# A change to a kernel

A Trainium2 kernel in raw Bass. Each change is traced through the code before it is run; then its result is given, and at the end why.

## The inputs

From the reference program:

~~~python
D_MODEL = 1024
BATCH = 1
SEQ = 512
DEPTH = 2
A_HEADS = 8
A_HEAD_DIM = 64
IDX_HEADS = 8
IDX_DIM = 64
TOPK_MAX = 256
B_HEADS = 8
Q_RANK = 256
KV_RANK = 128
NOPE_DIM = 64
ROPE_DIM = 32
V_DIM = 64
ROPE_THETA = 10000.0
NUM_BUCKETS = 32
MAX_DISTANCE = 128
D_FF = 2816
CONV_WIDTH = 3
Q_BLOCK = 128
LN_EPS = 1e-5
RMS_EPS = 1e-6
DEEPNORM_ALPHA = (2 * DEPTH) ** 0.25
DEEPNORM_BETA = (8 * DEPTH) ** -0.25
A_WIDTH = A_HEADS * A_HEAD_DIM
B_WIDTH = B_HEADS * V_DIM
SPLIT_SIZES = (A_WIDTH, A_WIDTH, A_WIDTH, IDX_HEADS * IDX_DIM, IDX_DIM, IDX_HEADS,
               Q_RANK, KV_RANK, ROPE_DIM, D_MODEL, D_MODEL)
IN_WIDTH = sum(SPLIT_SIZES)
CHUNK = 64
N_A_LAYERS = DEPTH // 2
N_B_LAYERS = DEPTH - N_A_LAYERS
RET_HEADS = 8
RET_QK_DIM = D_MODEL // RET_HEADS
RET_V_DIM = 2 * RET_QK_DIM
RET_QK_WIDTH = RET_HEADS * RET_QK_DIM
RET_WIDTH = RET_HEADS * RET_V_DIM
RET_IN_WIDTH = 2 * RET_QK_WIDTH + 2 * RET_WIDTH
DIFF_HEADS = 8
DIFF_V_DIM = 2 * DIFF_HEAD_DIM
EPS = 1e-6
def setup_inputs(seed=0):
    out = dict(first_inputs(seed))
    for name, value in second_inputs(seed + 1).items():
        if name != "x":
            out[name + "_2"] = value
    return out
def setup_inputs(seed=0):
    import zlib
    import numpy as np
    out = dict(_drawn_inputs(seed))
    spreads = {}
    factors = {'rel_bias': 8.0,
     'b_ada': 4.835,
     'q_norm_g': 8.0,
     'kv_norm_g': 8.0,
     'conv_b': 8.0,
     'kv_norm_2': 3.154,
     'lam_q2_2': 25.488,
     'lam_k2_2': 200.0,
     'sub_norm_b_2': 119.314,
     'lam_k1_2': 4.104}
    for name, (base, spread) in spreads.items():
        noise = np.random.default_rng([zlib.crc32(name.encode()), seed]).standard_normal(out[name].shape)
        drawn = base * np.exp(spread * noise) if base else spread * noise
        out[name] = jnp.asarray(drawn.astype(out[name].dtype))
    for name, factor in factors.items():
        out[name] = (out[name] * factor).astype(out[name].dtype)
    return out
~~~

## The kernel

This version passes the check below. Parts that the changes do not touch are left out, as marked.

~~~python
import math
from contextlib import ExitStack
import numpy as np
import concourse.bass as bass
from concourse import mybir
fp32 = mybir.dt.float32
fp32r = mybir.dt.float32r
bf16 = mybir.dt.bfloat16
i32 = mybir.dt.int32
ALU = mybir.AluOpType
ACT = mybir.ActivationFunctionType
P = 128
D = 1024
S = 512
DEPTH = 2
KD = D // P
NB = S // P
H = 8
HD = 64
# ... lines 20 to 28 left out
LN_EPS, RMS_EPS = 1e-5, 1e-6
SLOT = 2048
GSLOT = 11 * P
KB = 1024
# ... lines 33 to 37 left out
SLOT2_Q, SLOT2_V, SLOT2_GATE, SLOT2_OUTA, SLOT2_K2, SLOT2_V2, SLOT2_Q2, SLOT2_G2, SLOT2_OUTB, SLOTS2 = (
    0, 8, 16, 24, 32, 36, 40, 44, 48, 52)
TILE2_Q, TILE2_V, TILE2_GATE, TILE2_OUTA, TILE2_K2, TILE2_V2, TILE2_Q2, TILE2_G2, TILE2_OUTB, TILES2 = (
# ... lines 41 to 43 left out
Q_PRE, Q_POST, Q_KVN, Q_SUB, Q_LAM, NP2 = 0, 16, 32, 40, 41, 41 + 256
C_ID, C_ONE, C_MEAN, C_TRI, C_INV, C_SGN, C_LNE, C_RMSE, C_SEL, C_HALF, C_HOT, C_THR, NC = (
# ... lines 46 to 69 left out
    for at, half in ((D_RC, 64), (D_DC, 32)):
# ... lines 71 to 74 left out
    for at, half in ((D_SW1, 64), (D_SW2, 32)):
# ... lines 76 to 83 left out
def build(nc, a):
    ctx = ExitStack()
    with ctx:
        base = -(-nc.sbuf_base // 64) * 64
        def sb(name, shape, at, dt=fp32):
            return nc.alloc_sbuf_tensor_at(name, shape, dt, offset=base + int(at))
        def sem(name):
            return ctx.enter_context(nc.semaphore(name))
# ... lines 92 to 95 left out
        h_hi = sb("h_hi", [P, KD, S], 64 * KB, fp32r)
        h_lo = sb("h_lo", [P, KD, S], 80 * KB, fp32r)
# ... lines 98 to 109 left out
        par2 = keep("par2", NP2)
# ... lines 111 to 120 left out
        ln_tok = keep("ln_tok", 16)
        fac = keep("fac", 64)
        assert at <= 109 * KB, at
        ident, ones, mean_w = ck[:, C_ID:C_ID + P], ck[:, C_ONE:C_ONE + P], ck[:, C_MEAN:C_MEAN + P]
        causal = ck[:, C_TRI:C_TRI + 512]
        ln_eps, rms_eps = ck[:, C_LNE:C_LNE + 1], ck[:, C_RMSE:C_RMSE + 1]
# ... lines 127 to 159 left out
        ht = [sb(f"ht{i}", [P, S], (187 + 2 * i) * KB) for i in range(2)]
        sq = [sb(f"sq{i}", [P, S], (191 + 2 * i) * KB) for i in range(2)]
        rstd = sb("rstd", [P, S], 195 * KB)
# ... lines 163 to 198 left out
        on = [sb(f"on{i}", [P, 256], 90 * KB + 1024 * i) for i in range(2)]
        yt = [sb(f"yt{i}", [P, 2, P], 92 * KB + 1024 * i) for i in range(2)]
        bst = sb("bst", [P, 64], 94 * KB)
# ... lines 202 to 209 stand in the diff
        xt = sb("xt", [P, NB, D], 157 * KB)
        g2 = sb("g2", [P, H, S], 173 * KB)
        EX = [sb(f"EX{i}", [P, S], (189 + 2 * i) * KB) for i in range(4)]
        PD = [sb(f"PD{i}", [P, S], (197 + 2 * i) * KB) for i in range(2)]
        O2 = [sb("O20", [P, D], 201 * KB), sb("O21", [P, D], 4 * KB)]
# ... lines 215 to 217 left out
        gain_row = sb("gain_row", [P, D], 12 * KB)
# ... lines 219 to 222 left out
        half_power, y_sq, y_var, y_inv = fac[:, 40:48], fac[:, 48:56], fac[:, 56:60], fac[:, 60:64]
        banks = [ctx.enter_context(nc.psum_tensor(f"bank{i}", [P, 512], fp32)) for i in range(8)]
# ... lines 225 to 230 left out
        tile_done = sem("tile_done")
        tile_evac = sem("tile_evac")
        half_done = sem("half_done")
# ... lines 234 to 253 left out
        h_tmp = sem("h_tmp")
        h_hid = sem("h_hid")
        h_ready = sem("h_ready")
# ... lines 257 to 293 left out
        sq_ready = sem("sq_ready")
        sq_used = sem("sq_used")
# ... lines 296 to 304 left out
        std_done = sem("std_done")
# ... lines 306 to 308 left out
        x_ready = sem("x_ready")
# ... lines 310 to 321 left out
        qk_ready = sem("qk_ready")
# ... lines 323 to 339 left out
        g2_tanh = sem("g2_tanh")
        ms_done = sem("ms_done")
        ms_ready = sem("ms_ready")
# ... lines 343 to 348 stand in the diff
        fac_ready = sem("fac_ready")
        pool_c = sem("pool_chain")
        y_squared = sem("y_squared")
# ... lines 352 to 358 left out
        def tdone(l, t):
            return TILE_PRE + l * TILES + t + 1
        def slot_no(l, m):
            return l * SLOTS + m
        def hidx(l, which):
            return 2 * l + which
# ... lines 365 to 388 left out
        BIAS_BANKS = (2, 3, 6, 7)
# ... lines 390 to 515 left out
        def _(pool):
# ... lines 517 to 522 left out
            def lo(n, cols=SLOT):
                pool.wait_ge(w_hi_done, n + 1)
                lo_parts(n % 2, cols)
            def lo_loop(first, count, cols):
                with pool.Fori(0, count // 2) as it:
                    for s in range(2):
                        pool.wait_ge(w_hi_done, it * 2 + (first + s + 1))
                        lo_parts((first + s) % 2, cols)
            def norm_sub(l, which):
# ... lines 532 to 534 left out
                for f in range(3, KD):
                    if f == KD - 1:
                        pool.wait_ge(sq_used, KD * (k + 1))
                    nc.gpsimd.tensor_tensor(x[:, f, :], x[:, f, :], ht[0][:, :], ALU.subtract).then_inc(zs_ready, 1)
# ... lines 539 to 544 left out
            for l in range(DEPTH):
# ... lines 546 to 550 left out
                for h in range(H):
                    pool.wait_ge(q_rope, H * l + h + 1)
                    nc.gpsimd.tensor_tensor(qm[64:96, h, :], q_cos[h % 2][64:96, :], q_sin[h % 2][64:96, :], ALU.add
                                            ).then_inc(q_sum, 1)
                pool.wait_ge(q_sum, H * (l + 1))
                lo_loop(n + SLOT_QK, SLOT_UP - SLOT_QK, SLOT)
                lo(n + SLOT_UP)
                norm_sub(l, 0)
                lo(n + SLOT_UP + 1)
                lo_loop(n + SLOT_UP + 2, SLOT_DOWN - SLOT_UP - 2, SLOT)
                lo_loop(n + SLOT_DOWN, SLOTS - SLOT_DOWN, GSLOT)
# ... lines 562 to 571 stand in the diff
                h, i = divmod(U, NB)
# ... lines 573 to 579 stand in the diff
                n_pool += 1
                ins.then_inc(pool_c, 1)
                pool.wait_ge(pool_c, n_pool)
            def head_factors(i):
                e0 = esum[:, 16 * i:16 * i + 16].rearrange("p (h c) -> p h c", c=2)[:, :, 0]
                pool.wait_ge(o_sq, H * (i + 1))
                chain(nc.gpsimd.tensor_tensor(fac[:, 32:40], e0, e0, ALU.mult))
                chain(nc.gpsimd.tensor_tensor(fac[:, 32:40], small[:, 8 + 8 * (i % 2):16 + 8 * (i % 2)], fac[:, 32:40], ALU.add))
                chain(nc.gpsimd.tensor_tensor(fac[:, 8 * i:8 * i + 8], fac[:, 32:40], half_power, ALU.pow))
                pool.sem_inc(fac_ready, 1)
            def out_lo(i, c):
                at = (slice(None), slice(4 * c, 4 * c + 4), slice(i * P, (i + 1) * P))
                pool.wait_ge(ry_hi, NB * H + 2 * i + c + 1)
                nc.gpsimd.tensor_tensor(yo_lo[at], yd[c][:, :].rearrange("p (j q) -> p j q", j=4),
                                        yo_hi[at].bitcast(fp32), ALU.subtract).then_inc(ry_lo, 1)
# ... lines 595 to 619 left out
            for i in range(NB):
                pool.wait_ge(y_summed, i + 1)
                nc.gpsimd.tensor_tensor(y_inv[:, i:i + 1], y_var[:, i:i + 1], half_power[:, 0:1], ALU.pow).then_inc(y_scaled, 1)
        @block.tensor
        def _(pe):
            def wait_slot(l, m):
                pe.wait_ge(w_ready, slot_no(l, m) + 1)
            def wait_bank(l, t, nbanks=4):
                pe.wait_ge(tile_evac, tdone(l, t - nbanks))
            def mm3(out, w, cols, xh, xl, first, last):
                nc.tensor.matmul(out, w[0][:, cols], xh, start=first, stop=False)
                nc.tensor.matmul(out, w[0][:, cols], xl, start=False, stop=False)
                return nc.tensor.matmul(out, w[1][:, cols], xh, start=False, stop=last)
            def split(l, m):
                r = slot_no(l, m) % 2
                return w_hi[r], w_lo[r]
# ... lines 636 to 667 left out
            def bias_unit(i, G):
                n = (i + 1) * P
                bank = banks[BIAS_BANKS[G % 4]]
# ... lines 671 to 679 left out
            def ada_slot(k):
                half, s = divmod(k, 2)
# ... lines 682 to 706 left out
            def attention(l, kind):
                A = aidx(l, kind)
                q, kk, v = (qa, ka, va) if kind == 0 else (qm, km, vm)
# ... lines 710 to 774 left out
            def stat(w, bank, src, f, first=0):
                return nc.tensor.matmul(banks[bank][:, :], w, src, start=(f == first), stop=(f == KD - 1))
# ... lines 777 to 788 left out
            def norm_stats(l, which, f):
# ... lines 790 to 794 left out
                elif f == 7:
# ... lines 796 to 801 left out
                    for b in range(NB):
                        ins = nc.tensor.matmul(banks[6][:, b * P:(b + 1) * P], ln_tok[:, 8 + b:9 + b].broadcast_to([P, P]),
                                               ident, start=True, stop=True)
# ... lines 805 to 830 left out
            for l in range(DEPTH):
# ... lines 832 to 904 left out
                for half in range(2):
# ... lines 906 to 914 left out
                    for m in range(NB):
                        for k in range(4):
                            kk = 4 * half + k
# ... lines 918 to 962 left out
                def down(f):
                    for s in range(2):
# ... lines 965 to 972 left out
                        ins.then_inc(tile_done if s else half_done, 1)
# ... lines 974 to 979 left out
            def swap_loop(l, m, t, slots, dst, swaps, matrix, which, tables):
                n = slot_no(l, m)
                def swap(j, it=0):
                    pe.wait_ge(tile_evac, it * 4 + tdone(l, t + j))
                    pe.wait_ge(qk_ready, it * 4 + (swaps + j + 1))
# ... lines 985 to 987 left out
                def turned(j, it=0):
# ... lines 989 to 991 left out
                    tile(banks[j % 4][:, :], split(l, m + j // 2), (j % 2) * D, h_hi, h_lo, KD).then_inc(tile_done, 1)
# ... lines 993 to 996 left out
                pe.wait_ge(qk_ready, swaps + 1)
                nc.tensor.matmul(banks[4][:, :], matrix, dst[:, 0, :], start=True, stop=True).then_inc(sw_done, 1)
# ... lines 999 to 1004 left out
            def values_loop(m, t, groups):
                n = slot_no(2, m)
                with pe.Fori(0, groups) as it:
                    for half in range(2):
                        w = split(2, m + half)
                        pe.wait_ge(w_ready, it * 2 + (n + half + 1))
                        for b in range(NB):
                            if half == 0:
                                pe.wait_ge(tile_evac, it * 4 + tdone(2, t + b - 4))
                            for k in range(4):
                                kk = 4 * half + k
                                ins = mm3(banks[b][:, :],
                                          (h_hi[:, kk, b * P:(b + 1) * P], h_lo[:, kk, b * P:(b + 1) * P]), slice(0, P),
                                          w[0][:, k * 512:(k + 1) * 512], w[1][:, k * 512:(k + 1) * 512],
                                          kk == 0, kk == KD - 1)
                            if half:
# ... lines 1021 to 1038 stand in the diff
            pe.wait_ge(tile_evac, tdone(2, TILE2_OUTA - 1))
            def ret_scores(h):
                for b in range(NB):
                    if h:
# ... lines 1043 to 1075 left out
            def out_a(f, it=0):
                pe.wait_ge(w_ready, it * 2 + (slot_no(2, SLOT2_OUTA + f) + 1))
                pe.wait_ge(tile_evac, it * 2 + tdone(2, TILE2_OUTA + f - 2))
                tile(banks[f % 2][:, :], split(2, SLOT2_OUTA + f % 2), 0, y_hi, y_lo, 16).then_inc(tile_done, 1)
# ... lines 1080 to 1106 stand in the diff
                if k == 0:
                    wait_slot(2, m)
                    wait_bank(2, t, 2)
                ins = mm3(banks[2 + tt % 2][:, :], split(2, m), slice((tt % 2) * D + k * P, (tt % 2) * D + (k + 1) * P),
                          h_hi[:, k, :], h_lo[:, k, :], k == 0, k == KD - 1)
# ... lines 1112 to 1115 left out
            pe.wait_ge(qk_ready, 2 + 32)
            UB = 2 * DEPTH * NU
            OUT_BANK = (3, 4, 5, 6, 0, 1, 3, 4)
            def out_step(g, k):
                i, s = g // 2, 2 * (g % 2) + k // 4
                tokens = slice(i * P, (i + 1) * P)
                if k % 4 == 0:
                    wait_slot(2, SLOT2_OUTB + s)
# ... lines 1124 to 1137 left out
            def out_turn(i, c):
                bank = 7 if i == NB - 1 and c else 2
# ... lines 1140 to 1194 left out
        def _(act):
# ... lines 1196 to 1198 left out
            def chain(ins):
                nonlocal n_act
                n_act += 1
                ins.then_inc(act_c, 1)
                act.wait_ge(act_c, n_act)
# ... lines 1204 to 1234 left out
            for i, G in BIAS_UNITS:
# ... lines 1236 to 1238 left out
                if G in (10, 18, 23, 28):
                    half = (10, 18, 23, 28).index(G)
# ... lines 1241 to 1249 left out
            def evac(l, t, out, nb=4, **how):
                act.wait_ge(tile_done, tdone(l, t))
                return A_(out, banks[t % nb][:, :], how.pop("func", ACT.Copy), **how)
# ... lines 1253 to 1256 left out
            def softmax(l, kind):
# ... lines 1258 to 1260 left out
                for t in range(NU + 8):
                    tt = ended(kind, t - 1)
                    if tt is not None:
                        act.wait_ge(tile_done, tdone(l, BESIDE_TILE[kind] + tt))
                        if kind:
                            out, scale = (qa[:, tt, :], HD ** -0.5) if tt < 4 else (ka[:, tt - 4, :], 1.0)
                            A_(out, banks[2 + tt % 2][:, :], ACT.Copy, scale=scale).then_inc(tile_evac, 1)
                        else:
                            A_(gates_b[:, tt, :], banks[3][:, :], ACT.Copy).then_inc(tile_evac, 1)
# ... lines 1270 to 1275 left out
                    if 2 <= t <= NU + 1:
# ... lines 1277 to 1282 left out
                        A_(PT[u % 2][:, 0:n], banks[6 + u % 2][:, 0:n], ACT.Copy).then_inc(pt_evac, 1)
# ... lines 1284 to 1287 left out
            def norm_tile(l, which, t, f, split_after=None):
# ... lines 1289 to 1294 left out
                for j in ((), (), (), (), (0, 1), (2, 3), (4, 5, 6), (7,))[f]:
# ... lines 1296 to 1299 left out
                    if k * KD + j >= 2:
                        act.wait_ge(sq_used, k * KD + j - 1)
                    A_(ln_sq[j % 2][:, :] if j else banks[7][:, :], x[:, j, :], ACT.Square).then_inc(sq_ready, 1)
            def norm_tail(l, which, split_after):
                k = 2 * l + which
                act.wait_ge(rest_done, k + 1)
                A_(ht[0][:, :], banks[5][:, :], ACT.Copy).then_inc(rest_ready, 1)
                act.wait_ge(var_ready, k + 1)
                A_(ln_tok[:, 4:8], ln_tok[:, 4:8], ACT.Sqrt, bias=ln_eps).then_inc(std_done, 1)
                split_hi(l, *split_after)
                act.wait_ge(gb_ready, k + 1)
                for j in range(KD):
                    act.wait_ge(zn_ready, k * KD + j + 1)
                    A_(h_hi[:, j, :], banks[2 + j % 2][:, :], ACT.Identity, bias=ln_gb[:, 8 + j:9 + j]).then_inc(h_hid, 1)
                act.wait_ge(h_hid, KD * (k + 2))
            def x_shift(k, chunks):
# ... lines 1316 to 1326 stand in the diff
                        make_h(j)
                        if j == 3:
                            split_hi(0, 1)
                for t in range(8):
                    if t < 4:
                        evac(l, t, iq[:, t, :]).then_inc(tile_evac, 1)
                    elif t == 4:
# ... lines 1334 to 1336 left out
                        A_(ik2[64:128, :], banks[0][0:64, :], ACT.Copy).then_inc(tile_evac, 1)
                    else:
                        evac(l, t, c_raw[:, t - 5, :]).then_inc(tile_evac, 1)
# ... lines 1340 to 1347 left out
                for j in range(3):
                    act.wait_ge(tile_evac, tdone(l, 5 + j))
                    A_(c_sq[j][:, :], c_raw[:, j, :], ACT.Square).then_inc(c_sqd, 1)
                for u in range(len(PAIRS) + 1):
                    tt = ended(2, u - 1)
                    if u < len(PAIRS):
                        n = (PAIRS[u][0] + 1) * P
                        for c in range(2):
                            s_ = banks[4 + 2 * (u % 2) + c][:, 0:n]
                            act.wait_ge(idx_s, NI * l + 2 * u + c + 1)
                            A_(s_, s_, ACT.Relu, scale=HD ** -0.5).then_inc(idx_relu, 1)
                    if u == 1:
                        act.wait_ge(c_ssq, 3 * l + 2)
                        A_(c_sq[0][:, :], banks[2][:, :], ACT.Sqrt, bias=rms_eps, scale=1.0 / 256).then_inc(c_stdd, 1)
                    if u == 2:
                        act.wait_ge(c_ssq, 3 * (l + 1))
                        A_(c_sq[2][:, :], banks[2][:, :], ACT.Sqrt, bias=rms_eps, scale=1.0 / 128).then_inc(c_stdd, 1)
# ... lines 1365 to 1369 left out
                    if u == 7:
                        for j in range(3):
                            act.wait_ge(c_norm, 3 * l + j + 1)
                            A_(c_hi[:, j, :], c_raw[:, j, :], ACT.Copy).then_inc(c_hid, 1)
# ... lines 1374 to 1404 left out
                for f in range(KD):
                    A_(gates_b[:, f, :], gates_b[:, f, :], ACT.Sigmoid).then_inc(sig_ready, 1)
                    if f < 4:
                        A_(h_hi[:, f, :], qa[:, f, :], ACT.Copy).then_inc(ys_hi, 1)
# ... lines 1409 to 1411 left out
                for f in range(KD + 1):
# ... lines 1413 to 1415 left out
                    if f < KD:
                        act.wait_ge(br_sum, l * KD + f + 1)
                        A_(m_hi[:, f, :], banks[f % 4][:, :], ACT.Copy).then_inc(br_hi, 1)
                        if l == 0:
                            A_(x[:, f, :], x[:, f, :], ACT.Copy, scale=ALPHA).then_inc(x_alpha, 1)
# ... lines 1421 to 1424 left out
                with act.Fori(0, KF // 2) as it:
                    for s in range(2):
# ... lines 1427 to 1441 left out
                        A_(u_hi[:, bass.ds(it * 2 + s, 1), :].rearrange("p o s -> p (o s)"), banks[4 + s][:, :], ACT.Copy
                           ).then_inc(u_hid, 1)
                for f in range(KD):
                    act.wait_ge(half_done, HALVES * l + 2 + f)
                    cols = GSLOT if f < KD - 1 else SLOT
                    split_hi(l, SLOT_DOWN + 2 * f + 2, cols)
                    if f == 0:
# ... lines 1449 to 1460 stand in the diff
                    for q in range(4):
                        act.wait_ge(tile_done, it * 4 + tdone(2, t + q))
                        A_(dst[:, bass.ds(it * 4 + q, 1), :].rearrange("p o s -> p (o s)"), banks[q][:, :], ACT.Copy
                           ).then_inc(tile_evac, 1)
                        if q % 2:
                            split_hi_loop(it, 2, m + q // 2 + 2)
            def gate_loop(m, t, slots, dst):
# ... lines 1468 to 1475 left out
            for g in range(4):
                act.wait_ge(half_done, DEPTH * HALVES + g + 1)
                split_hi(2, SLOT2_V + 2 * g + 2)
                for f in range(4 * g, 4 * g + 4) if g < 2 else ():
                    x_shift(3, (f,))
                    act.wait_ge(x_ready, KD * 3 + f + 1)
                    act.wait_ge(sq_used, KD * 2 * DEPTH + f - 1)
                    A_(sq[f % 2][:, :], x[:, f, :], ACT.Square, scale=1.0 / 32).then_inc(sq_ready, 1)
                for b in range(NB):
                    evac(2, TILE2_V + 4 * g + b, vr[:, b, 512 * g:512 * g + 512]).then_inc(tile_evac, 1)
                split_hi(2, SLOT2_V + 2 * g + 3)
            act.wait_ge(qk_ready, 2 + 16)
            gate_loop(SLOT2_GATE, TILE2_GATE, 8, gr)
            def ret_hi(U):
                h, i = divmod(U, NB)
                act.wait_ge(ry_mul, U + 1)
                A_(y_hi[:, 2 * h:2 * h + 2, i * P:(i + 1) * P], yt[U % 2][:, :, :], ACT.Copy).then_inc(ry_hi, 1)
            for U in range(NB * H):
                p = U % 2
                act.wait_ge(r_var, U + 1)
                A_(bst[:, 32 + p:33 + p], bst[:, 16 + 2 * p + 1:18 + 2 * p], ACT.Sqrt, bias=ln_tok[:, 8 + U % NB:9 + U % NB]).then_inc(r_std, 1)
# ... lines 1497 to 1501 left out
                A_(on[p][:, :], banks[p][:, 0:256], ACT.Identity, bias=bst[:, 36 + p:37 + p], scale=bst[:, 34 + p:35 + p]
                   ).then_inc(on_ready, 1)
            ret_hi(NB * H - 3)
            ret_hi(NB * H - 2)
# ... lines 1506 to 1538 stand in the diff
            UB = 2 * DEPTH * NU
            def out_square(g):
                act.wait_ge(tile_done, tdone(2, TILE2_OUTB + g))
                if g >= 2:
                    act.wait_ge(y_squared, g - 1)
                A_(rope[:, S * (g % 2):S * (g % 2) + S], banks[(3, 4, 5, 6, 0, 1, 3, 4)[g]][:, :], ACT.Square, scale=1.0 / 32,
                   accum_out=y_sq[:, g:g + 1]).then_inc(y_squared, 1)
            def out_hi(i, c):
                act.wait_ge(ry_mul, NB * H + 2 * i + c + 1)
                A_(yo_hi[:, 4 * c:4 * c + 4, i * P:(i + 1) * P],
                   yd[c][:, :].rearrange("p (j q) -> p j q", j=4), ACT.Copy).then_inc(ry_hi, 1)
            for t in range(NU + 4):
                tt = 0 if t == 0 else ended(3, t - 1)
                if tt is not None:
                    act.wait_ge(tile_done, tdone(2, TILE2_G2 + tt))
                    A_(g2[:, tt, :], banks[2 + tt % 2][:, :], ACT.Tanh, scale=0.5).then_inc(g2_tanh, 1)
# ... lines 1555 to 1563 left out
                if 2 <= t <= NU + 1:
# ... lines 1565 to 1569 left out
                    A_(PT2[u % 2][:, 0:n], banks[6 + u % 2][:, 0:n], ACT.Copy).then_inc(pt_evac, 1)
# ... lines 1571 to 1596 left out
        def _(dve):
# ... lines 1598 to 1601 left out
            def chain(ins):
                nonlocal n_dve
                n_dve += 1
                ins.then_inc(dve_c, 1)
                dve.wait_ge(dve_c, n_dve)
            def f32(ap):
                return ap.bitcast(fp32)
# ... lines 1609 to 1634 left out
            def ada_halves(number, count, late, part, bank):
                acc = banks[bank][:, :]
                with dve.Fori(0, count) as it:
                    total = ada_acc[late][:, bass.ds(it + part, 1), :].rearrange("p o s -> p (o s)")
# ... lines 1639 to 1654 left out
            def ada_step_at(number, part, s, k):
                acc, total, w = banks[3][:, :], ada_acc[0][:, part, :], ada_mid[s][:, k * 512:(k + 1) * 512]
# ... lines 1657 to 1777 left out
            def residual(l, which, t, f):
# ... lines 1779 to 1799 left out
                if f in (1, 2, 3, 5, 6):
                    total = banks[2][:, :]
# ... lines 1802 to 1866 left out
            for l in range(DEPTH):
# ... lines 1868 to 1950 left out
                for f in range(KD + 1):
                    if f < KD:
# ... lines 1953 to 1955 left out
                        V.tensor_tensor(b, b, gates_b[:, f, :], ALU.add).then_inc(br_sum, 1)
# ... lines 1957 to 1968 left out
                with dve.Fori(0, KF // 2) as it:
                    for s in range(2):
# ... lines 1971 to 1988 left out
                        V.tensor_tensor(u_lo[:, j, :].rearrange("p o s -> p (o s)"), banks[4 + s][:, :],
                                        f32(u_hi[:, j, :].rearrange("p o s -> p (o s)")), ALU.subtract).then_inc(u_ready, 1)
# ... lines 1991 to 1996 left out
                            ada_take(1, 0)
                        affine(l, 1)
                    residual(l, 1, TILE_DOWN, f)
# ... lines 2000 to 2018 stand in the diff
                with dve.Fori(0, tiles // 2) as it:
                    for q in range(2):
                        g = swaps + q
                        xq = dst[:, bass.ds(it * 2 + q, 1), :].rearrange("p o s -> p (o s)")
                        dve.wait_ge(sw_done, it * 2 + (g + 1))
                        V.tensor_tensor(rt2[q][:, :], banks[4 + q][:, :], rope[:, S:2 * S], ALU.mult).then_inc(rot, 1)
# ... lines 2025 to 2046 stand in the diff
            V.reciprocal(ln_tok[:, 4:8], ln_tok[:, 0:4]).then_inc(ms_ready, 1)
            dve.wait_ge(ms_rep, 1)
            chain(V.tensor_copy(rope[:, 0:S], banks[6][:, :]))
# ... lines 2050 to 2054 left out
            dve.wait_ge(tile_evac, tdone(2, TILE2_OUTA - 1))
# ... lines 2056 to 2076 left out
            for U in range(NB * H):
# ... lines 2078 to 2086 left out
                chain(V.reciprocal(bst[:, 34 + p:35 + p], bst[:, 32 + p:33 + p]))
                if U >= 2:
                    dve.wait_ge(on_ready, U - 1)
                V.scalar_tensor_tensor(bst[:, 36 + p:37 + p], bst[:, 16 + 2 * p:17 + 2 * p], -1.0, bst[:, 34 + p:35 + p],
                                       ALU.mult, ALU.mult).then_inc(r_inv, 1)
                if i == 1 and h + 1 < H:
                    ret_weights(h + 1)
# ... lines 2094 to 2104 stand in the diff
                lk = par2[:, Q_LAM + 128 * c + 64:Q_LAM + 128 * c + 128]
                ins = V.tensor_tensor_reduce(out=osq[:, 64 * c:64 * c + 64], in0=lq, in1=lk, scale=1.0, scalar=0.0, op0=ALU.mult,
                                             op1=ALU.add, accum_out=small[:, c:c + 1])
            ins.then_inc(lam_ready, 1)
            chain(V.tensor_scalar(small[:, 5:6], par2[:, Q_SUB:Q_SUB + 1], 0.5 * (1.0 - LAMBDA_INIT) * RMS_EPS ** -0.5, None, ALU.mult))
            dve.wait_ge(lam_exp, 1)
            chain(V.tensor_tensor(small[:, 4:5], small[:, 2:3], small[:, 3:4], ALU.subtract))
            chain(V.tensor_scalar(small[:, 4:5], small[:, 4:5], LAMBDA_INIT, -1.0, ALU.add, ALU.mult))
# ... lines 2113 to 2118 left out
            def out_gate(i, c):
# ... lines 2120 to 2122 left out
                dve.wait_ge(yt_done, 2 * DEPTH * NB + 2 * i + c + 1)
# ... lines 2124 to 2126 left out
            for t in range(NU + 3):
# ... lines 2128 to 2141 left out
                if 1 <= t <= NU:
# ... lines 2143 to 2150 left out
                    V.scalar_tensor_tensor(PD[u % 2][:, 0:n], EX[2 * (u % 2) + 1][:, 0:n], ratio,
                                           EX[2 * (u % 2)][:, 0:n], ALU.mult, ALU.add).then_inc(wd_ready, 1)
# ... lines 2153 to 2183 left out
def kernel(x, c, positions, rel_bias, w_ada, b_ada, w_in, q_norm_g, w_uq, kv_norm_g, w_ukv, w_branch_a, w_branch_b,
# ... lines 2185 to 2231 left out
    par2 = np.concatenate([
# ... lines 2233 to 2235 left out
    before = np.concatenate([np.zeros((1, H), f), rel[:-1]])
# ... lines 2237 to 2257 left out
~~~

## The check

Each version is built for the chip and then run in the instruction-level simulator with its race detector on. The run must end, and the outputs must be finite and agree with the reference within bounds. A version can fail by a data race, a semaphore race, a deadlock, NaN or inf, wrong values, a read of memory that it has not written, or a refusal by the build. The simulator fills memory that was never written with NaN and refuses most reads of bytes that still belong to an earlier tile.

## Change 1, to the kernel above

~~~diff
--- before.py
+++ after.py
@@ -202,8 +202,8 @@
         y2 = sb("y2", [P, KD, S], 141 * KB)
         rt2 = [sb(f"rt2{i}", [P, S], (201 + 2 * i) * KB) for i in range(2)]
         sqp = [sb(f"sqp{i}", [P, S], (64 + 2 * i) * KB) for i in range(2)]
-        rstdp = sb("rstdp", [P, S], 68 * KB)
-        tp = [sb(f"tp{i}", [P, S], (70 + 2 * i) * KB) for i in range(2)]
+        ssum = sb("ssum", [P, S], 68 * KB)
+        tp = [sb(f"tp{i}", [P, S], (125 + 2 * i) * KB) for i in range(4)]
         k2 = sb("k2", [P, H, S], 109 * KB)
         q2 = sb("q2", [P, H, S], 125 * KB)
         v2 = sb("v2", [P, NB, D], 141 * KB)
@@ -343,6 +343,9 @@
         ms_inv = sem("ms_inv")
         ms_rep = sem("ms_rep")
         gate_scaled = sem("gate_scaled")
+        y_normed = sem("y_normed")
+        x_pool = sem("x_pool")
+        h_scaled = sem("h_scaled")
         xt_done = sem("xt_done")
         xt_copied = sem("xt_copied")
         gain_loaded = sem("gain_loaded")
@@ -562,10 +565,12 @@
                 lo(n + SLOTS)
                 norm_sub(l, 1)
                 lo(n + SLOTS + 1)
+            def token_factor(number):
+                pool.wait_ge(ms_ready, number)
+                nc.gpsimd.tensor_tensor(ln_tok[:, 12:16], ln_tok[:, 0:4], half_power[:, 0:4], ALU.pow).then_inc(ms_inv, 1)
             lo_loop(slot_no(2, 2), SLOT2_GATE - 2, SLOT)
             lo(slot_no(2, SLOT2_GATE))
-            pool.wait_ge(ms_ready, 1)
-            nc.gpsimd.tensor_tensor(ln_tok[:, 12:16], ln_tok[:, 0:4], half_power[:, 0:4], ALU.pow).then_inc(ms_inv, 1)
+            token_factor(1)
             lo(slot_no(2, SLOT2_GATE + 1))
             lo_loop(slot_no(2, SLOT2_GATE + 2), SLOT2_OUTA - SLOT2_GATE, SLOT)
             for U in range(NB * H):
@@ -573,7 +578,16 @@
                 at = (slice(None), slice(2 * h, 2 * h + 2), slice(i * P, (i + 1) * P))
                 pool.wait_ge(ry_hi, U + 1)
                 nc.gpsimd.tensor_tensor(y_lo[at], yt[U % 2][:, :, :], y_hi[at].bitcast(fp32), ALU.subtract).then_inc(ry_lo, 1)
-            lo_loop(slot_no(2, SLOT2_OUTA + 2), SLOT2_OUTB - SLOT2_OUTA - 2, SLOT)
+            lo_loop(slot_no(2, SLOT2_OUTA + 2), SLOT2_K2 - SLOT2_OUTA - 2, SLOT)
+            lo(slot_no(2, SLOT2_K2))
+            token_factor(2)
+            for f in range(3, KD):
+                pool.wait_ge(y_normed, f + 1)
+                nc.gpsimd.tensor_tensor(x[:, f, :], x[:, f, :], tp[f % 4][:, :], ALU.add).then_inc(x_pool, 1)
+            lo(slot_no(2, SLOT2_K2 + 1))
+            lo_loop(slot_no(2, SLOT2_K2 + 2), SLOT2_V2 - SLOT2_K2, SLOT)
+            token_factor(3)
+            lo_loop(slot_no(2, SLOT2_V2 + 2), SLOT2_OUTB - SLOT2_V2 - 2, SLOT)
             n_pool = 0
             def chain(ins):
                 nonlocal n_pool
@@ -1021,18 +1035,23 @@
                                 ins.then_inc(tile_done, 1)
                         if half == 0:
                             ins.then_inc(half_done, 1)
+            def mean_squares(bank, src):
+                for b in range(NB):
+                    ins = nc.tensor.matmul(banks[bank][:, b:b + 1], src[:, b * P:(b + 1) * P], ones[:, 0:1], start=True,
+                                           stop=True)
+                ins.then_inc(ms_done, 1)
+            def token_rows(number):
+                pe.wait_ge(ms_inv, number)
+                for b in range(NB):
+                    ins = nc.tensor.matmul(banks[6][:, b * P:(b + 1) * P], ln_tok[:, 12 + b:13 + b].broadcast_to([P, P]), ident,
+                                           start=True, stop=True)
+                ins.then_inc(ms_rep, 1)
             swap_loop(2, SLOT2_Q, TILE2_Q, 8, qk[:, :, :, :].rearrange("p h w s -> p (h w) s"), 0, mean_w, 0, 2)
             values_loop(SLOT2_V, TILE2_V, 4)
             pe.wait_ge(sq_used, KD * (2 * DEPTH + 1))
-            for b in range(NB):
-                ins = nc.tensor.matmul(banks[7][:, b:b + 1], rstd[:, b * P:(b + 1) * P], ones[:, 0:1], start=True, stop=True)
-            ins.then_inc(ms_done, 1)
+            mean_squares(7, rstd)
             slot_tiles(2, SLOT2_GATE, TILE2_GATE)
-            pe.wait_ge(ms_inv, 1)
-            for b in range(NB):
-                ins = nc.tensor.matmul(banks[6][:, b * P:(b + 1) * P], ln_tok[:, 12 + b:13 + b].broadcast_to([P, P]), ident,
-                                       start=True, stop=True)
-            ins.then_inc(ms_rep, 1)
+            token_rows(1)
             slot_tiles(2, SLOT2_GATE + 1, TILE2_GATE + 2)
             tiles_loop(2, SLOT2_GATE + 2, TILE2_GATE + 4, 6)
             pe.wait_ge(qk_ready, 2 + 16)
@@ -1080,27 +1099,48 @@
             e0 = KD * (2 * DEPTH + 1)
             out_a(0)
             out_a(1)
-            pe.wait_ge(sq_ready, e0 + 1)
-            stat(ones, 4, sqp[0][:, :], 0).then_inc(sq_used, 1)
             with pe.Fori(0, 3) as it:
                 for q in range(2):
                     out_a(2 + q, it)
-                    pe.wait_ge(sq_ready, it * 2 + (e0 + 2 + q))
-                    nc.tensor.matmul(banks[4][:, :], ones, sqp[(1 + q) % 2][:, :], start=False, stop=False
-                                     ).then_inc(sq_used, 1)
+            pe.wait_ge(sq_used, e0 + KD - 1)
+            mean_squares(5, ssum)
             pe.wait_ge(sq_ready, e0 + KD)
-            stat(ones, 4, sqp[1][:, :], KD - 1).then_inc(sq_used, 1)
-            for f in range(KD):
-                pe.wait_ge(sq_ready, KD * (2 * DEPTH + 2) + f + 1)
-                stat(ones, 4, sq[f % 2][:, :], f).then_inc(sq_used, 1)
-                pe.wait_ge(x_ready, KD * 2 * DEPTH + f + 1)
-                if f >= 3:
-                    pe.wait_ge(xt_copied, f - 2)
-                for b in range(NB):
-                    ins = nc.tensor.transpose(banks[5 + f % 3][:, b * P:(b + 1) * P], x[:, f, b * P:(b + 1) * P], ident)
-                ins.then_inc(xt_done, 1)
+            mean_squares(7, sqp[1])
+            token_rows(2)
             swap_loop(2, SLOT2_K2, TILE2_K2, 4, k2, 16, mean_w, 1, 5)
-            values_loop(SLOT2_V2, TILE2_V2, 2)
+            for g in range(2):
+                for half in range(2):
+                    w = split(2, SLOT2_V2 + 2 * g + half)
+                    wait_slot(2, SLOT2_V2 + 2 * g + half)
+                    for b in range(NB):
+                        if half == 0:
+                            wait_bank(2, TILE2_V2 + 4 * g + b)
+                        for k in range(4):
+                            kk = 4 * half + k
+                            ins = mm3(banks[b][:, :], (h_hi[:, kk, b * P:(b + 1) * P], h_lo[:, kk, b * P:(b + 1) * P]),
+                                      slice(0, P), w[0][:, k * 512:(k + 1) * 512], w[1][:, k * 512:(k + 1) * 512],
+                                      kk == 0, kk == KD - 1)
+                        if half:
+                            ins.then_inc(tile_done, 1)
+                        elif b == NB - 1:
+                            ins.then_inc(half_done, 1)
+                        if b % 2:
+                            f = 4 * g + 2 * half + b // 2
+                            if f == 0:
+                                pe.wait_ge(qk_ready, 2 + 24)
+                                pe.wait_ge(x_ready, KD * 2 * DEPTH + 3)
+                                pe.wait_ge(x_pool, KD - 3)
+                            if f >= 2:
+                                pe.wait_ge(xt_copied, f - 1)
+                            for c in range(NB):
+                                ins = nc.tensor.transpose(banks[4 + f % 2][:, c * P:(c + 1) * P], x[:, f, c * P:(c + 1) * P],
+                                                          ident)
+                            ins.then_inc(xt_done, 1)
+                    if g == 0 and half == 0:
+                        pe.wait_ge(sq_used, KD * (2 * DEPTH + 3))
+                        mean_squares(7, rstd)
+                    if g == 0 and half == 1:
+                        token_rows(3)
             swap_loop(2, SLOT2_Q2, TILE2_Q2, 4, q2, 24, mean_w, 2, 5)
             def gate_step(tt, k):
                 m, t = SLOT2_G2 + tt // 2, TILE2_G2 + tt
@@ -1316,11 +1356,6 @@
                 for f in chunks:
                     act.wait_ge(x_turned, KD * k + f + 1)
                     A_(x[:, f, :], x[:, f, :], ACT.Identity, bias=ln_ab[:, 8 + f:9 + f]).then_inc(x_ready, 1)
-            def rms_square(e, f, src, dst):
-                if e == 2:
-                    act.wait_ge(x_ready, KD * 2 * DEPTH + f + 1)
-                act.wait_ge(sq_used, KD * (2 * DEPTH + e) + f - 1)
-                A_(dst[f % 2][:, :], src[:, f, :], ACT.Square).then_inc(sq_ready, 1)
             for l in range(DEPTH):
                 if l == 0:
                     for j in range(2, KD):
@@ -1449,12 +1484,9 @@
                         x_shift(2 * l, range(KD))
                     norm_tile(l, 1, TILE_DOWN, f, (SLOT_DOWN + 2 * f + 3, cols))
                 norm_tail(l, 1, (SLOT_DOWN + 2 * KD + 1,))
-            def rms_root(e, out):
-                act.wait_ge(sq_used, KD * (2 * DEPTH + e + 1))
-                A_(out[:, :], banks[4][:, :], ACT.Sqrt, bias=rms_eps, scale=1.0 / D).then_inc(std_done, 1)
-            def take_h(which, chunks=range(KD)):
+            def take_h(chunks):
                 for j in chunks:
-                    act.wait_ge(h_tmp, KD * (which - 1) + j + 1)
+                    act.wait_ge(h_tmp, j + 1)
                     A_(h_hi[:, j, :], ht[j % 2][:, :], ACT.Copy).then_inc(h_hid, 1)
             def raw_loop(m, t, slots, dst):
                 with act.Fori(0, slots // 2) as it:
@@ -1506,33 +1538,45 @@
             ret_hi(NB * H - 1)
             k0 = KD * (2 * DEPTH + 1)
             for f in range(KD):
-                evac(2, TILE2_OUTA + f, y2[:, f, :], 2).then_inc(tile_evac, 1)
+                act.wait_ge(tile_done, tdone(2, TILE2_OUTA + f))
+                act.wait_ge(sq_used, k0 + f - 1)
+                A_(sqp[f % 2][:, :], banks[f % 2][:, :], ACT.Square, scale=1.0 / 32).then_inc(sq_ready, 1)
+                A_(y2[:, f, :], banks[f % 2][:, :], ACT.Copy).then_inc(tile_evac, 1)
                 split_hi(2, SLOT2_OUTA + f + 2)
-                act.wait_ge(tile_evac, tdone(2, TILE2_OUTA + f))
-                act.wait_ge(sq_used, k0 + f - 1)
-                A_(sqp[f % 2][:, :], y2[:, f, :], ACT.Square).then_inc(sq_ready, 1)
-            rms_root(1, rstdp)
+            for f in range(KD):
+                if f < 3:
+                    act.wait_ge(x_ready, KD * 2 * DEPTH + f + 1)
+                else:
+                    act.wait_ge(x_pool, f - 2)
+                if f >= 2:
+                    act.wait_ge(h_ready, KD * hidx(2, 1) + f - 1)
+                A_(banks[2 + f % 2][:, :], x[:, f, :], ACT.Identity, scale=par2[:, Q_KVN + f:Q_KVN + f + 1]).then_inc(h_scaled, 1)
+                act.wait_ge(h_scaled, f + 1)
+                A_(h_hi[:, f, :], banks[2 + f % 2][:, :], ACT.Copy).then_inc(h_hid, 1)
+            raw_loop(SLOT2_K2, TILE2_K2, 4, k2)
+            for f in range(KD):
+                act.wait_ge(sq_used, KD * (2 * DEPTH + 2) + f - 1)
+                A_(sq[f % 2][:, :], x[:, f, :], ACT.Square, scale=1.0 / 32).then_inc(sq_ready, 1)
             def xt_copy(f):
                 act.wait_ge(xt_done, f + 1)
-                A_(xt[:, :, f * P:(f + 1) * P], banks[5 + f % 3][:, :].rearrange("p (b q) -> p b q", b=NB), ACT.Copy
+                A_(xt[:, :, f * P:(f + 1) * P], banks[4 + f % 2][:, :].rearrange("p (b q) -> p b q", b=NB), ACT.Copy
                    ).then_inc(xt_copied, 1)
-            for f in range(KD):
-                rms_square(2, f, x, sq)
-                if f:
-                    xt_copy(f - 1)
-            rms_root(2, rstd)
-            xt_copy(KD - 1)
-            take_h(1)
-            raw_loop(SLOT2_K2, TILE2_K2, 4, k2)
             for g in range(2):
+                xt_copy(4 * g)
+                xt_copy(4 * g + 1)
                 act.wait_ge(half_done, DEPTH * HALVES + 4 + g + 1)
                 split_hi(2, SLOT2_V2 + 2 * g + 2)
                 if g == 1:
-                    take_h(2, range(4))
+                    take_h(range(4))
+                else:
+                    act.wait_ge(ms_inv, 3)
                 for b in range(NB):
-                    evac(2, TILE2_V2 + 4 * g + b, v2[:, b, g * 512:(g + 1) * 512]).then_inc(tile_evac, 1)
+                    evac(2, TILE2_V2 + 4 * g + b, v2[:, b, g * 512:(g + 1) * 512], func=ACT.Identity,
+                         scale=ln_tok[:, 12 + b:13 + b]).then_inc(tile_evac, 1)
+                    if b % 2:
+                        xt_copy(4 * g + 2 + b // 2)
                 split_hi(2, SLOT2_V2 + 2 * g + 3)
-            take_h(2, range(4, KD))
+            take_h(range(4, KD))
             raw_loop(SLOT2_Q2, TILE2_Q2, 4, q2)
             act.wait_ge(lam_ready, 1)
             A_(small[:, 2:4], small[:, 0:2], ACT.Exp).then_inc(lam_exp, 1)
@@ -2000,19 +2044,16 @@
                 norm_tail(l, 1)
                 if l == 0:
                     x_turn(1)
-            def rms_h(which, gain, e):
-                if e is not None:
-                    dve.wait_ge(std_done, 2 * DEPTH + e)
-                    chain(V.reciprocal(rstd[:, :], rstd[:, :]))
+            def rms_h(which, gain):
                 for j in range(KD + 1):
                     if j < KD:
                         dve.wait_ge(h_ready, KD * hidx(2, which) + j - 1)
-                        V.scalar_tensor_tensor(ht[j % 2][:, :], x[:, j, :], par2[:, gain + j:gain + j + 1], rstd[:, :],
+                        V.scalar_tensor_tensor(ht[j % 2][:, :], x[:, j, :], par2[:, gain + j:gain + j + 1], banks[6][:, :],
                                                ALU.mult, ALU.mult).then_inc(h_tmp, 1)
                     if j:
                         k = KD * hidx(2, which) + j - 1
                         dve.wait_ge(h_hid, k + 1)
-                        dve.wait_ge(h_tmp, KD * (which - 1) + j)
+                        dve.wait_ge(h_tmp, j)
                         V.tensor_tensor(h_lo[:, j - 1, :], ht[(j - 1) % 2][:, :], f32(h_hi[:, j - 1, :]), ALU.subtract
                                         ).then_inc(h_ready, 1)
             def rotate_loop(tiles, dst, t, swaps):
@@ -2025,22 +2066,17 @@
                         V.tensor_tensor(xq, xq, rope[:, 0:S], ALU.mult).then_inc(rot, 1)
                         dve.wait_ge(rot, it * 4 + (2 * g + 2))
                         V.tensor_tensor(xq, xq, rt2[q][:, :], ALU.add).then_inc(qk_ready, 1)
-            def post_norm(e, std, tmp, gain):
-                dve.wait_ge(std_done, 2 * DEPTH + e)
-                chain(V.reciprocal(std[:, :], std[:, :]))
-                for f in range(KD):
-                    chain(V.scalar_tensor_tensor(tmp[f % 2][:, :], y2[:, f, :], par2[:, gain + f:gain + f + 1], std[:, :],
-                                                 ALU.mult, ALU.mult))
-                    V.tensor_tensor(x[:, f, :], x[:, f, :], tmp[f % 2][:, :], ALU.add).then_inc(x_ready, 1)
+            def square_sum(total, src, base, count):
+                for f in range(count):
+                    dve.wait_ge(sq_ready, base + f + 1)
+                    dve.wait_ge(sq_used, base + f)
+                    V.tensor_tensor(total[:, :], total[:, :], src[f % 2][:, :], ALU.add).then_inc(sq_used, 1)
             dve.wait_ge(tab_loaded, 16 * 2)
             rotate_loop(16, qk[:, :, :, :].rearrange("p h w s -> p (h w) s"), TILE2_Q, 0)
             chain(V.memset(rstd[:, :], 0.0))
             chain(V.memset(half_power, -0.5))
             x_turn(3)
-            for f in range(KD):
-                dve.wait_ge(sq_ready, KD * 2 * DEPTH + f + 1)
-                dve.wait_ge(sq_used, KD * 2 * DEPTH + f)
-                V.tensor_tensor(rstd[:, :], rstd[:, :], sq[f % 2][:, :], ALU.add).then_inc(sq_used, 1)
+            square_sum(rstd, sq, KD * 2 * DEPTH, KD)
             dve.wait_ge(ms_done, 1)
             chain(V.tensor_scalar(ln_tok[:, 0:4], banks[7][:, 0:4], RMS_EPS, None, ALU.add))
             chain(V.tensor_scalar(ln_tok[:, 8:12], ln_tok[:, 0:4], RMS_EPS, None, ALU.mult))
@@ -2094,11 +2130,47 @@
             ret_gate(NB * H - 3)
             ret_gate(NB * H - 2)
             ret_gate(NB * H - 1)
-            post_norm(1, rstdp, tp, Q_POST)
-            rms_h(1, Q_KVN, 2)
+            chain(V.memset(ssum[:, :], 0.0))
+            square_sum(ssum, sqp, KD * (2 * DEPTH + 1), KD - 1)
+            dve.sem_inc(sq_used, 1)
+            dve.wait_ge(ms_done, 2)
+            chain(V.tensor_scalar(ln_tok[:, 0:4], banks[5][:, 0:4], RMS_EPS, None, ALU.add))
+            dve.wait_ge(ms_done, 3)
+            V.tensor_tensor(ln_tok[:, 0:4], banks[7][:, 0:4], ln_tok[:, 0:4], ALU.add).then_inc(ms_ready, 1)
+            dve.wait_ge(ms_rep, 2)
+            def normed(f):
+                if f >= 4:
+                    dve.wait_ge(x_pool if f == KD - 1 else x_ready, 1 if f == KD - 1 else KD * 2 * DEPTH + f - 3)
+                V.scalar_tensor_tensor(tp[f % 4][:, :], y2[:, f, :], par2[:, Q_POST + f:Q_POST + f + 1], banks[6][:, :],
+                                       ALU.mult, ALU.mult).then_inc(y_normed, 1)
+            def added(f):
+                dve.wait_ge(y_normed, f + 1)
+                V.tensor_tensor(x[:, f, :], x[:, f, :], tp[f][:, :], ALU.add).then_inc(x_ready, 1)
+            def key_lo(j):
+                dve.wait_ge(h_hid, KD * hidx(2, 1) + j + 1)
+                V.tensor_tensor(h_lo[:, j, :], banks[2 + j % 2][:, :], f32(h_hi[:, j, :]), ALU.subtract).then_inc(h_ready, 1)
+            normed(0)
+            added(0)
+            normed(1)
+            added(1)
+            normed(2)
+            normed(3)
+            added(2)
+            for j in range(KD):
+                key_lo(j)
+                if j + 4 < KD:
+                    normed(j + 4)
             dve.wait_ge(tab_loaded, 16 * 5)
             rotate_loop(8, k2, TILE2_K2, 16)
-            rms_h(2, Q_PRE + 8, None)
+            chain(V.memset(rstd[:, :], 0.0))
+            square_sum(rstd, sq, KD * (2 * DEPTH + 2), KD)
+            dve.wait_ge(ms_done, 4)
+            V.tensor_scalar(ln_tok[:, 0:4], banks[7][:, 0:4], RMS_EPS, None, ALU.add).then_inc(ms_ready, 1)
+            dve.wait_ge(ms_rep, 3)
+            dve.wait_ge(qk_ready, 2 + 24)
+            for j in range(H):
+                V.tensor_tensor(k2[:, j, :], k2[:, j, :], banks[6][:, :], ALU.mult)
+            rms_h(2, Q_PRE + 8)
             rotate_loop(8, q2, TILE2_Q2, 24)
             for c in range(2):
                 lq = par2[:, Q_LAM + 128 * c:Q_LAM + 128 * c + 64]
~~~

### Trace

1. The hunks in order.
 - Buffers: `rstdp` becomes `ssum` at 68 KB. `tp` grows to four slots at 125 to 133 KB.
 - Semaphores: `y_normed`, `x_pool` and `h_scaled` are new.
 - Pool: `token_factor(1..3)`, five adds into `x`, and the `lo` calls regrouped.
 - PE helpers: `mean_squares` and `token_rows` on banks 5, 6 and 7.
 - PE OUTA: the `stat` matmuls and the old transposes leave; two `mean_squares` and `token_rows(2)` come.
 - PE V2: `values_loop` is unrolled, with transposes into banks 4 and 5.
 - ACT: `rms_square` and `rms_root` leave. New are squares from PSUM, scaled `h` through banks 2 and 3, and `xt_copy` among the V2 evacuations.
 - DVE: `post_norm` becomes `square_sum`, `normed`, `added`, `key_lo` and a multiply of `k2`.

2. Space. `ssum` is 68 to 70 KB and `sqp` 64 to 68 KB, all inside `h_hi` (64 to 80 KB). `tp` is inside `q2` (125 to 141 KB). Is `h_hi` written while those sums are read? ACT's first `h_hi` write waits `x_ready` 33, from `added(0)`, which follows DVE's wait on `ms_rep` 2. PE issues that increment after both `mean_squares`, and matmuls complete in program order. That order holds. ACT writes `q2` after its own wait for `x_pool` 5, so the Pool reads of `tp` are over. If PE's `y_hi` or `y_lo` lie under `tp`, `ms_rep` 2 also follows every `out_a`.

3. Pool slots. The old loop covered 26 to 47 (22 slots). The new calls cover 26..31, 32, 33, 34..37 and 38..47, the same set with even loop counts. Slots 32 and 33 are split by ACT at OUTA f=6 and 7, before any `token_factor(2)` product is needed. `ms_ready` 3 comes from DVE after PE's half 0 of V2, which needs slot 36 only, already converted. No cycle there.

4. `tp` rotation. `normed(4)` waits `x_ready` 33, `normed(5)` 34 and `normed(6)` 35, matching `added(0..2)`. `normed(7)` waits `x_pool` 1, which is the Pool add that read `tp[3]`. On ACT, f=4 needs `x_pool` 2, hence `y_normed` 5, hence `normed(4)` after `key_lo(0)`, hence `h_hid` 41 from f=0. At f=7, `x_pool` 5 needs `normed(7)` after `key_lo(3)`. The chain always points backwards.

5. Banks 2 and 3. ACT writes bank 2 for f=2 after `h_ready` 41, that is after `key_lo(0)` read it. ACT's own copy reads follow `h_scaled`. While DVE reads bank 2, ACT is in bank 3 and `normed` reads bank 6. ACT may write fp32 to PSUM by the Trainium skill's PSUM page, and each vector operation has one PSUM tensor input. Legal.

6. Arithmetic. The squares carry `scale=1.0 / 32`, so the sum is divided by 1024. Bank 5 takes features 0 to 6 through `ssum` and bank 7 takes feature 7 through `sqp[1]`; DVE adds them with one epsilon. `k2` gets the token factor after its rotation, which is linear, and `v2` gets `ln_tok[:, 12 + b:13 + b]` per token partition. The values agree with the old formula.

7. V2 loop. Transposes f=0 and 1 go out in half 0, f=2 and 3 in half 1, and f=6 and 7 in the last half. f=0 waits `qk_ready` 26, `x_ready` 35 and `x_pool` 5; f=2 waits `xt_copied` 1. ACT copies 0 and 1 before `half_done`, then 2 after evacuation b=1 and 3 after b=3. PE's f=3 needs only `xt_copied` 2. `mean_squares(7, rstd)` waits `sq_used` 56, and `token_rows(3)` waits `ms_inv` 3; ACT's `ms_inv` 3 needs no evacuation first. `take_h(range(4))` in g=1 follows `half_done`, so PE is done with `h_hi[:, 0:4]`. `v2` overlies `y2` (both at 141 KB), but ACT's `ms_inv` 3 follows all of DVE's `normed` reads. These orders close.

8. `sq_used` by hand. At OUTA the base is 8 * 5 = 40. `square_sum(ssum, sqp, 40, 7)` takes it 41, ..., 47, each increment attached to an add that waited for the previous value. For f=6 DVE waits `sq_used` 46 and issues the add with `.then_inc(sq_used, 1)`. The next line is `dve.sem_inc(sq_used, 1)`, to reach 48, the base of the next sum. Is there a wait between the add of f=6 and that increment? None: the helper waits at the start of a trip, not after its last add, and no `chain` wraps it.

9. What does the bare increment mean? The Trainium skill's PSUM page classes semaphore operations as sequencer-only: the sequencer waits for earlier instructions to be dispatched, not complete, so such an increment may fire while the engine instruction is still in flight. From 46, the value 47 can therefore come either from the finished add of f=6 or from `sem_inc`.

10. Who waits for 47? PE does: `pe.wait_ge(sq_used, e0 + KD - 1)` is 40 + 7 = 47, directly before `mean_squares(5, ssum)`. If `sem_inc` arrives first, PE reads `ssum` while the add of feature 6 still writes it. ACT's first later square also waits 47, harmless by itself. Does `sq_ready` save PE? Its wait for 48 stands after the read of `ssum` and concerns ACT. By contrast Pool's `pool.sem_inc(fac_ready, 1)` follows a `chain` that waited for completion. Nothing printed closes this one.

11. Second sum. Its base is 48, its eight increments reach 56, and all are attached to adds. PE waits 56, so only the last add meets it. The eight `k2` multiplies carry no increment, but later DVE instructions in the same strict FIFO raise `qk_ready` to 34 before PE uses `k2`.

12. Weighing. Slots, banks, aliases and counts close. The one open place is the unchained `dve.sem_inc(sq_used, 1)`, which can meet PE's wait for 47 in place of the last add to `ssum`. The forecast is a report on that semaphore, with the race on `ssum` as its consequence. What remains uncertain is whether the simulator treats the bare increment as ordered behind the add.

Verdict before the run: it fails with a semaphore race (chance of passing: 23 in 100).

### Result

The version failed with a semaphore race.

~~~text
SemaphoreRace: PE (I-9676) waits for semaphore $185 sq_used >= 47, which can be met by DVE (I-18486) (incremented it to 45), DVE (I-18489) (incremented it to 46), DVE (I-18492) (incremented it to 47) and also by DVE (I-18486) (incremented it to 45), DVE (I-18489) (incremented it to 46), DVE (I-18493) (incremented it to 48): on hardware the wait may pass after either.
~~~

## Trying a fix

Steps 8 to 10 found it. DVE I-18486, I-18489 and I-18492 are the last adds into `ssum`, raising `sq_used` to 45, 46 and 47; I-18493 is `dve.sem_inc(sq_used, 1)`. PE I-9676 waits for 47, and the unchained increment can stand in for I-18492.

~~~diff
--- before.py
+++ after.py
@@ -2133,4 +2133,5 @@
             chain(V.memset(ssum[:, :], 0.0))
             square_sum(ssum, sqp, KD * (2 * DEPTH + 1), KD - 1)
+            dve.wait_ge(sq_used, KD * (2 * DEPTH + 2) - 1)
             dve.sem_inc(sq_used, 1)
             dve.wait_ge(ms_done, 2)
~~~

The new wait is for 8 * 6 - 1 = 47, so the bare increment is ordered after all increments that PE counts, and only the finished add of feature 6 can give 47. The total stays 48, the base of the next sum. The wait needs only DVE's seven adds, so it adds no cycle. The remaining risk is a second fault that this early stop hid, in the `tp` rotation or the V2 loop, whose counts close by hand. Chance of passing: 84 in 100.

The patched version passed the check.

The pass confirms that the added wait for 47 is enough for this check, and no second fault showed in it; the patched version was not run on a chip. The patch cures the fault: the bare increment now follows the completed add of feature 6. It gives up next to nothing, since DVE's following wait for `ms_done` 2 already needs PE's read of `ssum`.

## Why change 1 failed

The rule is that an increment outside a wait's count is safe when it is ordered after the wait, or after the increments that the wait counted. The bare `sem_inc` was ordered after neither. By the Trainium skill's PSUM page, a sequencer instruction waits only for earlier instructions to be dispatched.

A chip could be harmed: PE may read `ssum` without feature 6 and get a wrong mean square. How often was not measured.

Before the change, the printed increments of `sq_used` were attached to matmuls or adds.

The trace in hindsight. Steps 8 to 10 decided it and hold. They found that no wait separates the add of f=6 from the bare increment, and that PE's wait is the one both can meet.

The first result settles the doubt left in step 12: the checker does not treat the bare increment as ordered behind the add. Step 2's remark on `y_hi` and `y_lo` was conditional on addresses left out and carried no weight. The trace named no second fault, and the patched version showed none in the check.

To carry over. When a change adds a bare increment to a semaphore that engine instructions also raise, find every wait that it could help to meet in place of an increment that the wait counts. It is safe for such a wait if it is ordered after that wait, or after the completion of the increments that the wait counts.
